# A change to a kernel

A Trainium2 kernel in Tile. Each change is traced through the code before it is run; then its result is given, and at the end why.

## The inputs

From the reference program:

~~~python
D_MODEL = 1024
BATCH = 1
SEQ = 2048
DEPTH = 1
N_META = 16
GRID_W = 64
HEAD_DIM = 64
N_Q_HEADS = 8
N_KV_HEADS = 2
GQA_GROUP = N_Q_HEADS // N_KV_HEADS
ATTN_WIDTH = N_Q_HEADS * HEAD_DIM
KV_WIDTH = N_KV_HEADS * HEAD_DIM
FOURIER_GROUPS = 8
FOURIER_GROUP_DIM = 64
FOURIER_WIDTH = FOURIER_GROUPS * FOURIER_GROUP_DIM
MIX_WIDTH = FOURIER_WIDTH + ATTN_WIDTH
IN_WIDTH = 2 * FOURIER_WIDTH + ATTN_WIDTH + 2 * KV_WIDTH + ATTN_WIDTH
SPLIT_POINTS = (FOURIER_WIDTH, 2 * FOURIER_WIDTH, 2 * FOURIER_WIDTH + ATTN_WIDTH,
                2 * FOURIER_WIDTH + ATTN_WIDTH + KV_WIDTH,
                2 * FOURIER_WIDTH + ATTN_WIDTH + 2 * KV_WIDTH)
Q_BLOCK = 128
ROPE_THETA = 10000.0
AXIS_ROT_DIM = HEAD_DIM // 2
AXIS_N_FREQ = AXIS_ROT_DIM // 2
EPS = 1e-6
CHUNK = 64
QBLK = 128
P_DIM = 256
MLA_HEADS = 8
Q_LORA = 256
KV_LORA = 128
NOPE_D = 64
ROPE_D = 32
V_D = 64
ML_HEADS = 4
ML_HD = 128
ML_W = ML_HEADS * ML_HD
CONV_K = 4
MIX_W = MLA_HEADS * V_D + ML_W
TOP_K = 2
def setup_inputs(seed=0):
    out = dict(first_inputs(seed))
    for name, value in second_inputs(seed + 1).items():
        if name != "x":
            out[name + "_2"] = value
    return out
def setup_inputs(seed=0):
    import zlib
    import numpy as np
    out = dict(_drawn_inputs(seed))
    spreads = {}
    factors = {'b_fmix': 3.063,
     'q_norm_g': 8.0,
     'k_norm_g': 8.0,
     'q_norm_g_2': 5.097,
     'kv_norm_g_2': 4.708,
     'b_igate_2': 64.0,
     'ml_skip_2': 12.637,
     'b_router_group_2': 55.755,
     'b_router_expert_2': 23.401,
     'norm_ple_g_2': 38.911,
     'conv_b_2': 6.967,
     'mh_norm_g_2': 6.497,
     'norm_ffn_g_2': 3.478}
    for name, (base, spread) in spreads.items():
        noise = np.random.default_rng([zlib.crc32(name.encode()), seed]).standard_normal(out[name].shape)
        drawn = base * np.exp(spread * noise) if base else spread * noise
        out[name] = __import__('jax').numpy.asarray(drawn.astype(out[name].dtype))
    for name, factor in factors.items():
        out[name] = (out[name] * factor).astype(out[name].dtype)
    return out
~~~

## The kernel

This version passes the check below. Parts that the changes do not touch are left out, as marked.

~~~python
import itertools
import math
from contextlib import ExitStack
import numpy as np
import concourse.bass as bass
import concourse.tile as tile
from concourse import mybir
from concourse.masks import make_identity
F32 = mybir.dt.float32
F32R = mybir.dt.float32r
BF = mybir.dt.bfloat16
I32 = mybir.dt.int32
# ... lines 13 to 15 left out
PSUM = bass.MemoryType.PSUM
# ... lines 17 to 20 left out
D = 1024
class Env:
    def __init__(self, nc, tc, dram):
        self.nc, self.tc, self.d = nc, tc, dram
        self.side = "left"
    def pool(self, name, bufs, **k):
        k.setdefault("side", self.side)
        return self.tc.tile_pool(name=name, bufs=bufs, reuse_waits="tile", **k)
    def flip(self):
        self.side = "right" if self.side == "left" else "left"
    def beside(self, gen):
        self.flip()
        next(gen)
        self.flip()
# ... lines 35 to 38 left out
    def constants(self, pool):
        nc = self.nc
        self.ident = pool.tile([128, 128], F32, name="ident")
# ... lines 42 to 48 left out
        self.cols = pool.tile([128, 3, 64], F32, name="cols")
# ... lines 50 to 52 left out
def split(e, hi, lo, src, scale=None, eng=None):
    nc = e.nc
    if scale is None:
        nc.scalar.activation(hi, src, AF.Copy)
        (eng or nc.vector).tensor_tensor(lo, src, f32(hi), op=ALU.subtract)
    else:
        nc.scalar.activation(hi, src, AF.Copy, scale=scale)
        nc.vector.scalar_tensor_tensor(lo, src, scale, f32(hi), op0=ALU.mult, op1=ALU.subtract)
# ... lines 61 to 81 left out
    return bass.AP(tensor=ap.tensor, offset=ap.offset, ap=[[0, p], [1, n]])
HEAD = 42
def phase_a(e, beside):
    nc, tc, d = e.nc, e.tc, e.d
    FIN = e.scratch("FIN", [L, 512])
    FG = e.scratch("FG", [512, S])
    AG = e.scratch("AG", [512, S])
# ... lines 89 to 93 left out
    with ExitStack() as st:
        pool = lambda n, b, **k: st.enter_context(e.pool(n, b, **k))
        cst = pool("a_cst", 1)
        wp = pool("a_w", 2)
        ld = pool("a_ld", 2)
# ... lines 99 to 101 left out
        early = st.enter_context(ExitStack())
# ... lines 103 to 106 left out
        gcol = cst.tile([128, 8], F32, name="gcol")
# ... lines 108 to 112 left out
        U = {}
# ... lines 114 to 117 left out
        def prep(t):
            n = NM if t == 16 else 128
            src = d["meta_tokens"] if t == 16 else x[t * 128:(t + 1) * 128, :]
# ... lines 121 to 127 left out
            if t == 16:
                hi, lo = mhi, mlo
            else:
# ... lines 131 to 134 left out
                hi, lo = (u[:, :, c:c + 128] for u in U[t // 4])
# ... lines 136 to 141 left out
        def qk_post(name, p, t, n, r0):
# ... lines 143 to 152 left out
            src = qn
            if t != 16:
# ... lines 155 to 166 left out
                src = t1
            pend.append((name, src, nh, n, r0))
        def qk_store():
            name, src, nh, n, r0 = pend.pop(0)
# ... lines 171 to 182 left out
        for half in range(2):
            toks = list(range(8 * half, 8 * half + 8)) + ([16] if half == 0 else [])
            for ci, (name, c0, cn) in enumerate(chunks):
                whi = wp.tile([128, 8, 512], F32R, name="whi")
                wlo = wp.tile([128, 8, 512], F32R, name="wlo")
                for k in range(8):
                    ws = ld.tile([128, 512], F32, name="ws", bufs=3)
                    nc.sync.dma_start(ws[:, :cn], w_in[k * 128:(k + 1) * 128, c0:c0 + cn])
                    split(e, whi[:, k, :cn], wlo[:, k, :cn], ws[:, :cn], gcol[:, k:k + 1])
                if name in ("fin", "kv", "q"):
                    for i, t in enumerate(toks):
                        n = NM if t == 16 else 128
                        if ci == 0:
                            ahead = toks[i + (2 if half == 0 else 4):][:1]
# ... lines 197 to 200 left out
                        if t == 16:
                            hi, lo = mhi, mlo
                        else:
                            c = (t % 4) * 128
                            hi, lo = (u[:, :, c:c + 128] for u in U[t // 4])
# ... lines 206 to 224 left out
                else:
                    dst = FG if name == "fg" else AG
                    for m in range(4):
                        for q in range(2 * half, 2 * half + 2):
# ... lines 229 to 235 left out
                            hi, lo = U[q]
# ... lines 237 to 243 left out
def rope1_table():
    rows = S // 64
# ... lines 246 to 281 left out
def fourier(e, psum, side):
    nc, d = e.nc, e.d
    FIN = e.scratch("FIN", [L, 512])
    FG = e.scratch("FG", [512, S])
    MIXT = e.scratch("MIXT", [1024, S])
    YD = e.scratch("YD", [22, 48 * 2, 512])
    with ExitStack() as st:
# ... lines 289 to 321 left out
        for c in range(4):
# ... lines 323 to 325 left out
            for k2 in range(22):
# ... lines 327 to 332 left out
                yield
            frf = fr.rearrange("p r a b -> p r (a b)")
            for q in range(4):
# ... lines 336 to 343 left out
                yield
def phase_c(e, side):
    nc, tc, d = e.nc, e.tc, e.d
    AG = e.scratch("AG", [512, S])
# ... lines 348 to 355 left out
    with ExitStack() as st:
        other = "left" if side == "right" else "right"
        near = lambda n, b, **k: st.enter_context(e.pool(n, b, side=other, **k))
        far = lambda n, b, **k: st.enter_context(e.pool(n, b, side=side, **k))
        qp = [far("c_q0", 1)]
        kp = [far("c_k0", 1)]
        ld = far("c_ld", 1)
        hd = far("c_hd", 3)
        pmx = far("c_pmx", 2, space=PSUM)
        K = {}
        Q = {}
        def load_kv(g):
            kh = kp[g].tile([128, L], F32R, name="kh")
            kl = kp[g].tile([65, L], F32R, name="kl")
            for half in range(2):
                kf = ld.tile([128, L // 2], F32, name="kf")
                c = slice(half * (L // 2), (half + 1) * (L // 2))
# ... lines 373 to 377 left out
            vf = ld.tile([128, 17, 64], F32, name="vf")
# ... lines 379 to 382 left out
            for p, sl in ((128, slice(0, 16)), (NM, slice(16, 17))):
# ... lines 384 to 389 left out
        def load_q(u):
            h, b = divmod(u, NB)
            qf = ld.tile([64, QB], F32, name="qf", bufs=2)
# ... lines 393 to 402 left out
        def max_step(u, s):
# ... lines 404 to 407 left out
            if j < 4:
                nc.tensor.matmul(p, t1[:, i * 128:(i + 1) * 128], kh[:, j * 512:(j + 1) * 512], start=True, stop=True)
                nc.vector.reduce_max(mx[:, i, j:j + 1], p, axis=AX.X)
            else:
                nc.tensor.matmul(p[:, :NM], t1[:, i * 128:(i + 1) * 128], kh[:, S:L], start=True, stop=True)
                nc.vector.reduce_max(mx[:, i, j:j + 1], p[:, :NM], axis=AX.X)
        def max_done(u):
            t1, t2, ag, mx = Q[u]
            m = hd.tile([128, 8], F32, name="m")
            nc.vector.reduce_max(m, mx, axis=AX.X)
            return m
        def max_turn(u, m):
            t2 = Q[u][1]
            p = pmx.tile([128, 512], F32, name="pmx")
            nc.tensor.transpose(p[:8, :128], m, e.ident)
# ... lines 423 to 425 left out
        NU = 8 * NB
        load_kv(0)
        load_q(0)
        yield
        for s in range(40):
            max_step(0, s)
            yield
        max_turn(0, max_done(0))
        yield
        qp.append(far("c_q1", 1))
        beside = fourier(e, lambda: pmx.tile([128, 512], F32, name="pmx"), side)
        kp.append(near("c_k1", 1))
        qp.append(near("c_q2", 1))
# ... lines 439 to 445 left out
        def scores(u, i):
# ... lines 447 to 449 left out
            p = pss.tile([128, QB], F32, name="ps")
            for j in range(QB // 512):
                c = slice(j * 512, (j + 1) * 512)
# ... lines 453 to 455 left out
            nc.scalar.activation(pe[:n], p[:n], AF.Exp, scale=0.125)
# ... lines 457 to 461 left out
        def values(u, i, between):
# ... lines 463 to 467 left out
            for j in range(QB // 512):
                if j:
                    between()
                c = slice(j * 512, (j + 1) * 512)
# ... lines 472 to 474 left out
        def finish(u):
# ... lines 476 to 478 left out
            for j, acc in enumerate(A.pop(u)):
# ... lines 480 to 490 left out
        steps = [(u, i) for u in range(NU) for i in range(17)]
        todo = []
        turn = None
        def next_max(i):
            nonlocal turn
            if todo:
                max_step(*todo.pop(0))
                if not todo:
                    turn = i + 1, u + 1, max_done(u + 1)
        for n, (u, i) in enumerate(steps):
# ... lines 501 to 508 left out
            if n >= LAG:
                values(*steps[n - LAG], lambda: next_max(i))
            if turn and i == turn[0]:
                max_turn(*turn[1:])
                turn = None
            next_max(i)
            if i >= 13 or i % 4 == 3:
                next(beside, None)
                if i >= 14:
                    next(beside, None)
        for n in range(len(steps) - LAG, len(steps)):
            values(*steps[n], lambda: None)
        for _ in beside:
            pass
def load_split(*args, **kw):
    g = split_steps(*args, **kw)
    w = next(g)
# ... lines 526 to 553 stand in the diff
        pool = lambda n, b, **k: st.enter_context(e.pool(name + n, b, **k))
        if not early:
            op, wp = pool("o", 2), pool("w", 1)
        stage = pool("st", 2)
        ld = pool("ld", 2)
        mp = [pool("m0", 1)]
        if early:
            wp = pool("w", 1)
        ps = pool("ps", 2, space=PSUM)
        M = {}
        def load(t):
            mf = ld.tile([128, 8, 128], F32, name="mf")
            nc.sync.dma_start(mf, MIX.rearrange("(k p) s -> p k s", p=128)[:, :, t * 128:(t + 1) * 128])
            M[t] = mf
        def halve(t):
            mh = mp[t > 0].tile([128, 8, 128], F32R, name="mh")
            ml = mp[t > 0].tile([128, 8, 128], F32R, name="ml")
            split(e, mh, ml, M.pop(t))
            return mh, ml
        W = []
        for j in range(2):
            W.append(load_split(e, wp, stage, w, 1024, 512, f"w{j}", c0=j * 512))
            if j == 0:
                load(0)
                first = halve(0)
        load(1)
        if early:
            yield
# ... lines 582 to 584 left out
        mp.append(pool("m1", 2))
        xp = pool("x", 2)
# ... lines 587 to 591 left out
        for t in range(16):
            r = slice(t * 128, (t + 1) * 128)
            if t and t + 1 < 16:
                load(t + 1)
            mh, ml = halve(t) if t else first
            xt = xp.tile([128, D], F32, name="xt")
            nc.sync.dma_start(xt, res[r, :])
            p = ps.tile([128, D], F32, name="p")
            for j, (wh, wl) in enumerate(W):
# ... lines 601 to 606 left out
def phase_d(e):
# ... lines 608 to 621 left out
    yield from project_out(e, MIXT, d["w_out"][0], d["x"][0], d["final_g"], "d_", post, False)
def phase_e(e, then):
# ... lines 624 to 633 left out
    with ExitStack() as st:
        pool = lambda n, b, **k: st.enter_context(e.pool(n, b, **k))
        cst = pool("e_cst", 1)
        ld = pool("e_ld", 3)
# ... lines 638 to 641 left out
        wp = pool("e_w", 1)
        pt = pool("e_pt", 2, space=PSUM)
        pm = pool("e_pm", 3, space=PSUM)
        gcol = cst.tile([128, 8], F32, name="gcol")
        nc.sync.dma_start(gcol, d["norm_mix_g_2"][0].rearrange("(k p) -> p k", p=128))
# ... lines 647 to 652 left out
        for k in range(8):
            ws = ld.tile([128, 512], F32, name="ws")
            rows = w_in[k * 128:(k + 1) * 128]
            nc.sync.dma_start(ws[:, :416], rows[:, :416])
            nc.sync.dma_start(ws[:, 416:NT], rows[:, 1440:1448])
            split(e, th[:, k], tl[:, k], ws[:, :NT], gcol[:, k:k + 1])
        fh, fl = load_split(e, wp, ld, w_in, 1024, 1024, "f", gcol, 416)
        U = {}
        GB = 256
# ... lines 662 to 668 left out
        def prep(g):
            hi = ut.tile([128, 8, GB], F32R, name="uhi")
            lo = ut.tile([128, 8, GB], F32R, name="ulo")
            for i in range(GB // 128):
                t = g * (GB // 128) + i
                xt = ld.tile([128, D], F32, name="xt", bufs=2)
# ... lines 675 to 680 left out
                c = slice(i * 128, (i + 1) * 128)
                for j in range(2):
                    p = pt.tile([128, 4, 128], F32, name="pt")
                    for a in range(4):
                        nc.tensor.transpose(p[:, a, :], xt[:, (4 * j + a) * 128:(4 * j + a + 1) * 128], e.ident)
                    split(e, hi[:, 4 * j:4 * j + 4, c], lo[:, 4 * j:4 * j + 4, c], p)
            U[g] = (hi, lo)
        prep(0)
        pend = []
        def tm_store():
            t, cn = pend.pop(0)
            c = slice(t * 128, (t + 1) * 128)
            pp = pt.tile([128, 4, 128], F32, name="pt")
            for a in range(3):
                nc.tensor.transpose(pp[:, a, :], cn[:, a * 128:(a + 1) * 128], e.ident)
            nc.tensor.transpose(pp[:72, 3, :], cn[:, 384:456], e.ident)
# ... lines 697 to 703 left out
        for g in range(NG):
            if g + 1 < NG:
                prep(g + 1)
            else:
                e.beside(then)
            hi, lo = U.pop(g)
            for i in range(GB // 128):
                t = g * (GB // 128) + i
                c = slice(i * 128, (i + 1) * 128)
                p = pm.tile([128, 512], F32, name="pm")
                for k in range(8):
                    mm3(e, p[:, :NT], (hi[:, k, c], lo[:, k, c]), (th[:, k], tl[:, k]), k == 0, k == 7)
# ... lines 716 to 728 left out
                pend.append((t, cn))
                if len(pend) > 1:
                    tm_store()
            s = slice(g * GB, (g + 1) * GB)
# ... lines 733 to 735 left out
            for m in range(8):
                p = pm.tile([128, 512], F32, name="pm")
                c = slice(m * 128, (m + 1) * 128)
                for k in range(8):
                    mm3(e, p[:, :GB], (fh[:, k, c], fl[:, k, c]), (hi[:, k], lo[:, k]), k == 0, k == 7)
                ev = wk.tile([128, GB], F32, name="ev")
                if m < 4:
                    nc.vector.tensor_copy(xm[:, m, 3:], p[:, :GB])
                    nc.sync.dma_start(XM[c, s], xm[:, m, 3:])
                    nc.scalar.activation(ev, xm[:, m, 0:GB], AF.Identity, scale=taps[:, m, 0:1], bias=taps[:, m, 4:5])
# ... lines 746 to 757 left out
def phase_r(e):
    nc, tc, d = e.nc, e.tc, e.d
    CT = e.scratch("CT", [32, S])
    ST = e.scratch("ST", [32, S])
# ... lines 762 to 766 left out
        nc.sync.dma_start(pos, bass.AP(tensor=d["positions_2"].tensor, offset=d["positions_2"].offset, ap=[[0, 16], [256, 8], [1, 256]]))
# ... lines 768 to 790 left out
def phase_f(e, then):
# ... lines 792 to 796 left out
    ST = e.scratch("ST", [32, S])
# ... lines 798 to 802 left out
    GB = 512
    with ExitStack() as st:
        pool = lambda n, b, **k: st.enter_context(e.pool(n, b, **k))
        wp = pool("f_w", 1)
        wsp = pool("f_ws", 1)
        xp = [pool("f_x0", 1)]
        X = {}
        def load(g):
            c = slice(g * GB, (g + 1) * GB)
            xf = xp[0].tile([128, 3, GB], F32, name="xf")
            nc.sync.dma_start(xf[:, 0:2, :], CQN.rearrange("(k p) s -> p k s", p=128)[:, :, c])
            nc.sync.dma_start(xf[:, 2, :], CKN[:, c])
            xh = xp[g % 2].tile([128, 3, GB], F32R, name="xh")
            xl = xp[g % 2].tile([128, 3, GB], F32R, name="xl")
            split(e, xh, xl, xf)
            X[g] = xh, xl
        wq = [wp.tile([128, 2, 8, 128], F32R, name="wqh"), wp.tile([128, 2, 8, 128], F32R, name="wql")]
        wk_ = [wp.tile([128, 512], F32R, name="wkh"), wp.tile([128, 512], F32R, name="wkl")]
        wv = [wp.tile([128, 512], F32R, name="wvh"), wp.tile([128, 512], F32R, name="wvl")]
        for k in range(2):
            ws = wsp.tile([128, 768], F32, name="ws")
# ... lines 824 to 832 left out
        for k in range(2):
            ws = wsp.tile([128, 768], F32, name="ws")
# ... lines 835 to 843 left out
        ld = pool("f_ld", 2)
        wk = pool("f_wk", 2)
        ps = pool("f_ps", 6, space=PSUM)
        e.stage = ld
        for g in range(S // GB):
# ... lines 849 to 872 left out
            rows = lambda T: T.rearrange("(m p) s -> p m s", p=128)[:, :, c]
# ... lines 874 to 900 left out
def phase_g(e, then):
# ... lines 902 to 910 left out
    NU = 8 * NB
# ... lines 912 to 914 left out
    with ExitStack() as st:
# ... lines 916 to 925 left out
        late, early, neg = mrow[:, 0:128], mrow[:, 128:256], mrow[:, 256:320]
# ... lines 927 to 990 left out
        ld = top("g_ld", 1)
# ... lines 992 to 998 left out
        def max_step(u, s):
            i, k0, n, last = s
# ... lines 1001 to 1020 left out
        def scores(u, i):
            ka, kb, vh, vl = K[u // NB]
            t1, t2, t3, mx = Q[u]
            c0 = first_col(u, i)
            k = slice(i * 128, (i + 1) * 128)
            diag = i * 128 >= (u % NB) * QB
            p = pss.tile([128, QB], F32, name="ps")
# ... lines 1028 to 1043 left out
        def values(u, i):
# ... lines 1045 to 1048 left out
            c0 = first_col(u, i)
# ... lines 1050 to 1065 left out
        LEAD = 22
        REST = 20
        steps = [(u, i) for u in range(NU) for i in range(nkt(u))]
        queue = [(u, s) for u in range(NU) for s in max_steps(u)]
        beside = mlstm(e, top, lambda: pmx.tile([128, 512], F32, name="pmx"), len(steps) + LEAD - REST)
# ... lines 1071 to 1080 left out
        for n in range(-LEAD, len(steps) + LAG):
# ... lines 1082 to 1091 left out
            if beside and next(beside, True):
                beside = None
# ... lines 1094 to 1098 left out
NC = S // CL
def gates(e, pool):
# ... lines 1101 to 1106 left out
    ps = pool("hg_ps", 1, space=PSUM)
# ... lines 1108 to 1164 left out
    nc.scalar.activation(y, cm, AF.Exp, scale=-1.0, bias=mp)
# ... lines 1166 to 1175 left out
def mlstm(e, pool, psum, steps):
# ... lines 1177 to 1185 left out
    xp = pool("h_x", 3)
# ... lines 1187 to 1204 left out
    def load(x):
        ci, h0 = x
        t0 = ci * CL
        xm = xp.tile([128, 2, CL], F32, name="xm")
        xc = xp.tile([128, 2, CL], F32, name="xc")
        for T, w in ((XM, xm), (XC, xc)):
            nc.sync.dma_start(w, T[h0 * 128:(h0 + 2) * 128].rearrange("(h p) s -> p h s", p=128)[:, :, t0:t0 + CL])
        negm = xp.tile([128, 2, CL], F32, name="negm", bufs=2)
        wint = xp.tile([128, 2, CL], F32, name="wint", bufs=2)
        for T, w in ((MR, negm), (WI, wint)):
            nc.sync.dma_start(w, bass.AP(tensor=T.tensor, offset=T.offset + (h0 * NC + ci) * CL, ap=[[0, 128], [NC * CL, 2], [1, CL]]))
        R[x] = (xc, xm, negm, wint)
# ... lines 1217 to 1239 left out
    def turn(x):
        ci, h0 = x
        xc, xm, w, qs, ks, qw = R[x]
        p = pj()
        for i in range(2):
            nc.tensor.matmul(p[:, 0, i], xm[:, i], wm[:, 2, h0 + i, :], start=True, stop=True)
        for i in range(2):
            nc.tensor.transpose(p[:, 1, i], ks[:, i], e.ident)
        v1 = wk.tile([128, 2, 130], F32, name="v1")
        nc.gpsimd.memset(v1[:, :, 128:130], 1.0)
        nc.scalar.activation(v1[:, :, :128], p[:, 0], AF.Copy)
        kw = wk.tile([128, 2, CL], F32, name="kw")
        c = h0 * NC + ci
        ws = e.cols[:, 1, c:c + NC + 1:NC]
        V.tensor_mul(kw, p[:, 1], ws[:, :, None].to_broadcast([128, 2, CL]))
        R[x] = (xc, w, qs, ks, qw, v1, kw)
# ... lines 1256 to 1328 left out
    stages = (load, decay, project, turn, weigh, combine, divide, update, spread, norm, gate)
    after = (0, 3, 6, 8, 10, 12, 13, 14, 15, 17, 19)
    items = [(ci, h0) for ci in range(NC) for h0 in (0, 2)]
    plan = {}
    for k, x in enumerate(items):
        for f, a in zip(stages, after):
            plan.setdefault(k * (steps - 21) // len(items) + a, []).append((f, x))
    for n in range(max(plan) + 1):
        for f, x in plan.get(n, []):
            f(x)
        yield
def phase_i(e, route):
# ... lines 1341 to 1347 left out
    def post(wk, sm, pt, gb):
# ... lines 1349 to 1353 left out
        split(e, wr[:, :, :36], wr[:, :, 64:100], wf)
# ... lines 1355 to 1357 left out
        HH, HT = {}, {}
        e.psum = lambda: pt.tile([128, 4, 128], F32, name="pt").rearrange("p a b -> p (a b)")
        def turn(t):
            if t % 2 == 0:
                HT[0] = [wk.tile([128, 8, 256], F32R, name="hT" + n, bufs=1) for n in "hl"]
            h = HH.pop(t)
            c = slice((t % 2) * 128, (t % 2) * 128 + 128)
            for j in range(2):
                p = pt.tile([128, 4, 128], F32, name="pt")
                for i in range(4):
                    k = 4 * j + i
                    nc.tensor.transpose(p[:, i, :], h[:, k * 128:(k + 1) * 128], e.ident)
                split(e, HT[0][0][:, 4 * j:4 * j + 4, c], HT[0][1][:, 4 * j:4 * j + 4, c], p)
        def logits(t):
            hi, lo = HT[0]
            p = pt.tile([128, 4, 128], F32, name="pt").rearrange("p a b -> p (a b)")[:, :256]
            for k in range(8):
                full = lambda: nc.tensor.matmul(p[:100], wr[:, k], hi[:, k], start=k == 0, stop=k == 7)
                part = lambda: nc.tensor.matmul(p[:36], wr[:, k, :36], lo[:, k], start=False, stop=False)
# ... lines 1377 to 1382 left out
        def run(t, r, y):
# ... lines 1384 to 1392 left out
            if t > 0:
                turn(t - 1)
            if t and t % 2 == 0:
                logits(t - 2)
            if t in (1, 8, 16):
                e.beside(route)
        return run
    yield from project_out(e, MIX2, d["w_o_2"][0], X1, d["norm_ffn_g_2"], "i_", post, True)
def phase_j(e, keep):
# ... lines 1402 to 1405 left out
    T = 8
    pers = keep.enter_context(tc.tile_pool(name="pers", bufs=1, side=e.side))
# ... lines 1408 to 1411 left out
    e.tok = pers.tile([128, 2, 32], I32, name="tok")
    e.dst = pers.tile([128, 2, 32], I32, name="dst")
    e.tok2 = pers.tile([128, 16], I32, name="tok2")
    e.cnt = pers.tile([128, 32], F32, name="cnt")
    with ExitStack() as st:
        pool = lambda n, b, **k: st.enter_context(e.pool(n, b, **k))
        sb = pool("j_sb", 1)
        wk = pool("j_wk", 4)
        ps = pool("j_ps", 1, space=PSUM)
        f = lambda name, *shape, dt=F32: sb.tile([128] + list(shape), dt, name=name)
# ... lines 1422 to 1431 left out
        U = f("U", 128, dt=BF)
        nc.gpsimd.memset(U, 1.0)
        nc.gpsimd.affine_select(out=U, in_=U, pattern=[[1, 128]], compare_op=ALU.is_gt, fill=0.0, base=0, channel_multiplier=-1)
        on = f("on", 128, dt=BF)
        nc.gpsimd.memset(on, 1.0)
        def first_max(x, n, name):
            m = f(name + "m", T)
            V.reduce_max(m, x, axis=AX.X)
# ... lines 1440 to 1445 left out
            V.tensor_reduce(i, q, axis=AX.X, op=ALU.min)
# ... lines 1447 to 1452 left out
        pl = [ps.tile([128, 64], F32, name=f"pl{q}") for q in range(2)]
# ... lines 1454 to 1456 left out
        yield
        for half in range(2):
            ht = slice(half * T, (half + 1) * T)
# ... lines 1460 to 1462 left out
            for t in range(T):
                nc.tensor.transpose(p[:, t, :], lt[:36, t * 128:(t + 1) * 128], e.ident[:36, :36])
# ... lines 1465 to 1472 left out
            V.reduce_sum(gs, gx, axis=AX.X)
# ... lines 1474 to 1494 left out
            for s, i in enumerate((i1, i2)):
# ... lines 1496 to 1512 left out
            V.reduce_sum(e.rank[:, ht], pr, axis=AX.X)
# ... lines 1514 to 1521 left out
                    nc.tensor.matmul(pl[j], ro[:, j * 128:(j + 1) * 128], rhs[:, t, s], start=half == 0 and n == 0, stop=half == 1 and n == 2 * T - 1)
            if half == 0:
                yield
        v = f("v", 2, 2, 32)
        for j in range(2):
            V.tensor_copy(v[:, j], pl[j].rearrange("p (q c) -> p q c", q=2))
        list_indices(e, sb, v, e.tok, e.dst)
# ... lines 1529 to 1556 stand in the diff
                q = pm.tile([128, 512], F32, name="q", bufs=2)
# ... lines 1558 to 1566 stand in the diff
    a = sb.tile([128, 2, n], F32, name="li_a")
    z = sb.tile([128, 2, n], F32, name="li_z")
    ti = sb.tile([128, 2, n], I32, name="li_t")
    V.scalar_tensor_tensor(a, v[:, :, 0], 64.0, v[:, :, 1], op0=ALU.mult, op1=ALU.add)
    V.tensor_scalar(z, a, 0.0, 8192.0, op0=ALU.is_equal, op1=ALU.mult)
    V.tensor_scalar(a, a, -1.0, None, op0=ALU.add)
    V.tensor_add(z, z, a)
    V.tensor_copy(dst, z)
    V.tensor_scalar(a, a, 0.0, None, op0=ALU.max)
    V.tensor_copy(ti, a)
    V.tensor_scalar(tok, ti, 1, None, op0=ALU.arith_shift_right)
KW = 2
def phase_k(e, last):
    nc, tc, d = e.nc, e.tc, e.d
    HF = e.scratch("HF", [S, D])
    Y = e.scratch("Y", [2 * S, D])
    with ExitStack() as st:
# ... lines 1584 to 1621 stand in the diff
            nc.gpsimd.indirect_dma_start(out=xr, out_offset=None, in_=HF, in_offset=bass.IndirectOffsetOnAxis(ap=tok, axis=0))
            return xr
        def scatter(y, dst):
            nc.gpsimd.indirect_dma_start(out=Y, out_offset=bass.IndirectOffsetOnAxis(ap=dst, axis=0), in_=y, in_offset=None,
                                         bounds_check=2 * S - 1, oob_is_err=False)
        def turn(xr, hi, lo):
            for j in range(2):
                p = pt.tile([128, 4, 128], F32, name="pt")
                for i in range(4):
                    k = 4 * j + i
                    nc.tensor.transpose(p[:, i, :], xr[:, k * 128:(k + 1) * 128], e.ident)
                split(e, hi(j), lo(j), p)
        def tiles1():
            return [xp.tile([128, 8, 128], F32R, name="x" + h) for h in "hl"]
        def turn1(xr, x):
            turn(xr, lambda j: x[0][:, 4 * j:4 * j + 4], lambda j: x[1][:, 4 * j:4 * j + 4])
        def turn2(xr, x2):
            for j in range(2):
                p = pt.tile([128, 4, 128], F32, name="pt")
                for i in range(4):
                    k = 4 * j + i
                    nc.tensor.transpose(p[:, i, :], xr[:, k * 128:(k + 1) * 128], e.ident)
                pv = p.rearrange("p i (e c) -> p i e c", e=2)
                h, l = (x2[:, 4 * j:4 * j + 4, :, q, :] for q in range(2))
                split(e, h, l, pv)
        def tile_s():
            return op.tile([128, 256], F32, name="sg")
        def hidden(w, x, sg, beside=lambda k: None):
            g = pg.tile([128, 512], F32, name="g1")
            for k in range(8):
                mm3(e, g, (x[0][:, k], x[1][:, k]), (w[0][:, k], w[1][:, k]), k == 0, k == 7)
                beside(k)
            nc.scalar.activation(sg, g[:, :256], AF.Silu)
            nc.vector.tensor_mul(sg, sg, g[:, 256:])
        def both(out, x, hi, lo, start, stop):
            full = lambda: nc.tensor.matmul(out, x.rearrange("p q c -> p (q c)"), hi, start=start, stop=stop)
            part = lambda: nc.tensor.matmul(out[0:64], x[:, 0], lo, start=False, stop=False)
            for f in (part, full) if stop else (full, part):
                f()
        def hidden2(w, x2, i):
            g = pg.tile([128, 512], F32, name="g2")
            for k in range(8):
                both(g, x2[:, k, i], w[0][:, k], w[1][:, k], k == 0, k == 7)
            t = op.tile([64, 512], F32, name="t2", bufs=1)
            nc.scalar.activation(t, g[64:128], AF.Copy)
            nc.vector.tensor_add(t, t, g[0:64])
            sg = op.tile([64, 256], F32, name="sg2")
            nc.scalar.activation(sg, t[:, :256], AF.Silu)
            nc.vector.tensor_mul(sg, sg, t[:, 256:])
            return sg
        def out_a(sg):
            p = pt.tile([128, 4, 128], F32, name="pt")
            for i in range(2):
                nc.tensor.transpose(p[:, i, :], sg[:, i * 128:(i + 1) * 128], e.ident)
            a = [op.tile([128, 2, 128], F32R, name="a" + n) for n in "hl"]
            split(e, a[0], a[1], p[:, 0:2])
            return a
        def out_b(w, a, dst):
            yp = py.tile([128, D], F32, name="py")
            for j in range(2):
                c = slice(j * 512, (j + 1) * 512)
                for k in range(2):
                    mm3(e, yp[:, c], (a[0][:, k], a[1][:, k]), (w[0][:, k, c], w[1][:, k, c]), k == 0, k == 1)
            y = op.tile([128, D], F32, name="y")
            nc.scalar.activation(y[:, :512], yp[:, :512], AF.Copy)
            nc.vector.tensor_copy(y[:, 512:], yp[:, 512:])
            scatter(y, dst)
        def out2_a(sg):
            p = pt.tile([128, 4, 128], F32, name="pt")
            for i in range(2):
                nc.tensor.transpose(p[:, i, :64], sg[:, i * 128:(i + 1) * 128], e.ident[:64, :64])
            a = op.tile([128, 2, 2, 64], F32R, name="a2")
            split(e, a[:, :, 0], a[:, :, 1], p[:, 0:2, :64])
            return a
        def out2_b(w, a, dst):
            yp = py.tile([128, D], F32, name="py")
            for j in range(2):
                c = slice(j * 512, (j + 1) * 512)
                for k in range(2):
                    both(yp[:, c], a[:, k], w[0][:, k, c], w[1][:, k, c], k == 0, k == 1)
            y = op.tile([64, D], F32, name="y2", bufs=1)
            nc.scalar.activation(y, yp[64:128], AF.Copy)
            nc.vector.tensor_add(y, y, yp[0:64])
            scatter(y, dst)
# ... lines 1706 to 1713 stand in the diff
        turn2(gather(e.tok2[:, 0:1], "xr2", 1), x2)
        G = {1: gather(e.tok[:, 0, 1:2], "xr")}
        RT = e.scratch("RT", [256])
        nc.sync.dma_start(RT.rearrange("(o n) -> o n", o=1), e.iota[0:1, :])
        nb = sb.tile([1, 65], I32, name="nb")
        nf = sb.tile([1, 65], F32, name="nf")
        nc.vector.tensor_scalar(nf[:, :32], e.cnt[0:1, :], 63.0, None, op0=ALU.add)
        nc.vector.reduce_max(nf[:, 32:33], nf[:, :32], axis=AX.X)
# ... lines 1722 to 1725 left out
        with tc.If(most > 1):
            with tc.For_i(0, 32) as x:
                n = nc.values_load(nb[0:1, bass.ds(x, 1)], min_val=0, max_val=17)
                with tc.For_i(1, n) as j:
                    xj = sb.tile([128, 2], F32, name="xj")
                    for i, r in enumerate((x, j)):
                        a = RT[bass.ds(r, 1)]
                        nc.sync.dma_start(xj[:, i:i + 1], bass.AP(tensor=a.tensor, offset=a.offset, ap=[[0, 128], [1, 1]]))
# ... lines 1734 to 1742 left out
                    for i in range(32):
                        ro = xp.tile([128, 128], BF, name="ro")
                        nc.vector.tensor_scalar(ro, e.iota[:, :128], rj[:, i:i + 1], None, op0=ALU.is_equal)
                        nc.tensor.matmul(p[:, 0, :2], ro, rhs[:, i], start=i == 0, stop=i == 31)
                    v = sb.tile([128, 2, 2, 1], F32, name="v")
                    nc.vector.tensor_copy(v[:, 0, :, 0], p[:, 0, :2])
                    nc.vector.tensor_copy(v[:, 1, :, 0], p[:, 0, :2])
# ... lines 1750 to 1770 stand in the diff
                if k == TURN and x < 31:
                    turn1(G[x + 1], X[x + 1])
                if k == OUT2 and second:
                    a2.append(out2_a(sg2))
# ... lines 1775 to 1810 stand in the diff
    WT = e.scratch("WT", [S, 2])
    PP = e.scratch("PP", [S, D])
    out = d["out"]
# ... lines 1814 to 1827 stand in the diff
        nc.sync.dma_start(wt, WT.rearrange("(t p) c -> p t c", p=128))
        x0 = pool("l_x0", 1)
        XT, HT = {}, {}
# ... lines 1831 to 1837 stand in the diff
        pt = pool("l_pt", 2, space=PSUM)
        pm = pool("l_pm", 1, space=PSUM)
        def head(t):
            r = slice(t * 128, (t + 1) * 128)
            x = XT.pop(t, None)
            if x is None:
                x = ld.tile([128, D], F32, name="x", bufs=4)
                (nc.gpsimd if t < 4 else nc.sync).dma_start(x, X2[r, :])
            yy = ld.tile([128, 2, D], F32, name="yy")
# ... lines 1847 to 1855 left out
        def turn(t, j):
            x = XT[t][0]
            if j == 0:
                HT[t] = [wk.tile([128, 8, 128], F32R, name=n) for n in ("hh", "hl")]
            hh, hl = HT[t]
            p = pt.tile([128, 4, 128], F32, name="pt")
            for i in range(4):
                k = 4 * j + i
                nc.tensor.transpose(p[:, i, :], x[:, k * 128:(k + 1) * 128], e.ident)
            split(e, hh[:, 4 * j:4 * j + 4], hl[:, 4 * j:4 * j + 4], p)
        for t in range(2):
            head(t)
        for j in range(2):
            turn(0, j)
        for t in range(16):
            r = slice(t * 128, (t + 1) * 128)
            hh, hl = HT.pop(t)
            x, rs = XT.pop(t)
            pp = ld.tile([128, D], F32, name="pp")
            (nc.gpsimd if t < 2 else nc.sync).dma_start(pp, PP[r, :])
            pg = pm.tile([128, D], F32, name="pg", bufs=2)
            for j in range(2):
                if t + 1 < 16:
                    turn(t + 1, j)
                o = slice(j * 512, (j + 1) * 512)
                for k in range(8):
                    mm3(e, pg[:, o], (hh[:, k], hl[:, k]), (wg[0][:, k, o], wg[1][:, k, o]), k == 0, k == 7)
            if t + 2 < 16:
                head(t + 2)
            sg = wk.tile([128, D], F32, name="sg")
            nc.scalar.activation(sg, pg, AF.Sigmoid, scale=rs)
            nc.vector.tensor_mul(sg, sg, pp)
            nc.gpsimd.tensor_tensor(sg, sg, x, op=ALU.add)
            ss = sm.tile([128, 1], F32, name="ss")
            junk = wk.tile([128, D], BF, name="junk", bufs=1)
            nc.scalar.activation(junk, sg, AF.Square, accum_out=ss)
            rstd_pow(e, ss, D)
            nc.vector.scalar_tensor_tensor(sg, sg, ss, gb, op0=ALU.mult, op1=ALU.mult)
            nc.sync.dma_start(out[0, r, :], sg)
LATE = 11
def body(e):
    tc = e.tc
    with tc.tile_pool(name="consts", bufs=1) as cp:
        e.constants(cp)
        e.flip()
        phase_r(e)
        e.flip()
        attention = phase_c(e, "left" if e.side == "right" else "right")
        phase_a(e, attention)
        e.flip()
        for _ in attention:
            pass
        for _ in phase_d(e):
            pass
        e.flip()
        with ExitStack() as st:
            route = phase_j(e, st)
            out = phase_i(e, route)
            latent = phase_g(e, out)
            heads = phase_f(e, latent)
            phase_e(e, heads)
            for rest in (heads, latent, out):
                e.flip()
# ... lines 1919 to 1933 stand in the diff
                pass
            e.flip()
            for _ in last:
                pass
def shape_constants():
    m1, m2, m3 = fourier_tables()
    return {"rope1": rope1_table(), "dft1": m1, "dft2": m2, "dft3": m3,
            "freq": np.repeat(np.array(FREQ, np.float32), 8)[:, None].copy()}
def kernel(**inputs):
# ... lines 1943 to 1946 left out
    for name, a in list(inputs.items()) + list(shape_constants().items()):
        a = np.ascontiguousarray(np.asarray(a))
        arrays["in_" + name] = a
        dram[name] = nc.dram_tensor("in_" + name, list(a.shape), mybir.dt.from_np(a.dtype), kind="ExternalInput").ap()
# ... lines 1951 to 1955 left out
~~~

## The check

Each version is built for the chip and then run in the instruction-level simulator with its race detector on. The run must end, and the outputs must be finite and agree with the reference within bounds. A version can fail by a data race, a semaphore race, a deadlock, NaN or inf, wrong values, a read of memory that it has not written, or a refusal by the build. The simulator fills memory that was never written with NaN and refuses most reads of bytes that still belong to an earlier tile. Tile gives a tile its slot at its first write; tiles of one tag take their slots in the order in which the code first writes them, while other ready work may be reordered; a deadlock over slots is found when the kernel is built.

## Change 1, to the kernel above

~~~diff
--- before.py
+++ after.py
@@ -526,28 +526,35 @@
     for _ in g:
         pass
     return w
-def split_steps(e, pool, stage, src, rows, cols, name, scale=None, c0=0, step=512, bufs=None, stage_name="ws", eng=None, ahead=0):
+def split_steps(e, pool, stage, src, rows, cols, name, scale=None, c0=0, step=512, bufs=None, stage_name="ws", eng=None):
     nc = e.nc
     nk = rows // 128
     hi = pool.tile([128, nk, cols], F32R, name=name + "h")
     lo = pool.tile([128, nk, cols], F32R, name=name + "l")
-    parts = [(k, c, min(step, cols - c)) for c in range(0, cols, step) for k in range(nk)]
-    staged = []
-    def load():
-        k, c, n = parts[len(staged)]
-        ws = stage.tile([128, step], F32, name=stage_name, bufs=bufs)
-        nc.sync.dma_start(ws[:, :n], src[k * 128:(k + 1) * 128, c0 + c:c0 + c + n])
-        staged.append(ws[:, :n])
-    for _ in range(ahead):
-        load()
     yield hi, lo
-    for i, (k, c, n) in enumerate(parts):
-        if len(staged) == i:
-            load()
-        split(e, hi[:, k, c:c + n], lo[:, k, c:c + n], staged[i], None if scale is None else scale[:, k:k + 1], eng)
-        if ahead and len(staged) < len(parts):
-            load()
-        yield
+    for c in range(0, cols, step):
+        n = min(step, cols - c)
+        for k in range(nk):
+            ws = stage.tile([128, step], F32, name=stage_name, bufs=bufs)
+            nc.sync.dma_start(ws[:, :n], src[k * 128:(k + 1) * 128, c0 + c:c0 + c + n])
+            split(e, hi[:, k, c:c + n], lo[:, k, c:c + n], ws[:, :n], None if scale is None else scale[:, k:k + 1], eng)
+            yield
+def load_raw(e, pool, src, rows, cols, name):
+    w = pool.tile([128, rows // 128, cols], F32, name=name)
+    n = max(1, 2048 // cols)
+    for k in range(0, rows // 128, n):
+        e.nc.sync.dma_start(w[:, k:k + n], src.rearrange("(k p) c -> p k c", p=128)[:, k:k + n])
+    return w
+def split_raw(e, pool, raw, name, scale=None, step=512):
+    nk, cols = raw.shape[1:]
+    hi = pool.tile([128, nk, cols], F32R, name=name + "h")
+    lo = pool.tile([128, nk, cols], F32R, name=name + "l")
+    yield hi, lo
+    for c in range(0, cols, step):
+        c = slice(c, c + step)
+        for k in range(nk):
+            split(e, hi[:, k, c], lo[:, k, c], raw[:, k, c], None if scale is None else scale[:, k:k + 1])
+            yield
 def project_out(e, MIX, w, res, g, name, post, early):
     nc, tc, d = e.nc, e.tc, e.d
     with ExitStack() as st:
@@ -1529,28 +1536,35 @@
         V.tensor_copy(e.tok2[0:64], e.tok[0:64, 1, 0:32:2])
         V.tensor_copy(e.tok2[64:128], e.tok[64:128, 1, 1:32:2])
         yield
-def embed(e, tiles, side):
+def load_embed(e, pool, tiles):
+    w = load_raw(e, pool, e.d["w_ple_2"][0], 256, 1024, "wq")
+    x = pool.tile([128, len(tiles), 256], F32, name="xq")
+    e.nc.sync.dma_start(x, e.d["p_2"][0, 0, tiles.start * 128:tiles.stop * 128].rearrange("(t p) c -> p t c", p=128))
+    return w, x
+def embed(e, tiles, loaded, side):
     with ExitStack() as st:
         pool = lambda n, b, **k: st.enter_context(e.pool(n, b, **k))
         nc, d = e.nc, e.d
         PP = e.scratch("PP", [S, D])
         wp = pool("m_w", 1)
-        ld = pool("m_ld", 3)
         wk = pool("m_wk", 2)
         pt = pool("m_pt", 2, space=PSUM, side=side)
         pm = pool("m_pm", 1, space=PSUM, side=side)
-        w = load_split(e, wp, ld, d["w_ple_2"][0], 256, 1024, "wq")
-        yield
-        def tile_of(t):
-            r = slice(t * 128, (t + 1) * 128)
-            x = ld.tile([128, 256], F32, name="x")
-            nc.sync.dma_start(x, d["p_2"][0, 0, r, :])
+        parts = split_raw(e, wp, loaded[0], "wq")
+        w = next(parts)
+        def turn(t):
             p = pt.tile([128, 2, 128], F32, name="pt")
             for i in range(2):
-                nc.tensor.transpose(p[:, i, :], x[:, i * 128:(i + 1) * 128], e.ident)
+                nc.tensor.transpose(p[:, i, :], loaded[1][:, t - tiles.start, i * 128:(i + 1) * 128], e.ident)
             h = wk.tile([128, 2, 128], F32R, name="h")
             l = wk.tile([128, 2, 128], F32R, name="l")
             split(e, h, l, p)
+            return h, l
+        x = turn(tiles[0])
+        for _ in parts:
+            pass
+        for t in tiles:
+            (h, l), x = x, turn(t + 1) if t + 1 in tiles else None
             y = wk.tile([128, D], F32, name="y")
             for j in range(2):
                 o = slice(j * 512, (j + 1) * 512)
@@ -1558,9 +1572,8 @@
                 for k in range(2):
                     mm3(e, q, (h[:, k], l[:, k]), (w[0][:, k, o], w[1][:, k, o]), k == 0, k == 1)
                 nc.scalar.activation(y[:, o], q, AF.Copy)
-            nc.sync.dma_start(PP[r, :], y)
-        for t in tiles:
-            tile_of(t)
+            nc.sync.dma_start(PP[t * 128:(t + 1) * 128, :], y)
+            yield
 def list_indices(e, sb, v, tok, dst):
     V = e.nc.vector
     n = v.shape[3]
@@ -1584,38 +1597,38 @@
         pool = lambda n, b, **k: st.enter_context(e.pool(n, b, **k))
         early = st.enter_context(ExitStack())
         far = lambda n, b: st.enter_context(e.pool(n, b, side="left" if e.side == "right" else "right"))
-        slots = [(early.enter_context(e.pool("k_w0", 1)), far("k_d0", 1))]
-        stg = early.enter_context(e.pool("k_st", 10))
-        slots.append((far("k_w1", 1), far("k_d1", 1)))
+        slots = [early.enter_context(e.pool("k_w0", 1)), far("k_w1", 1)]
+        W, WD = ([[p.tile([128, k, c], F32R, name=n + h) for h in "hl"] for p in ps]
+                 for n, k, c, ps in (("g", 8, 512, slots), ("d", 2, 1024, slots[1:] * 2)))
+        stg = early.enter_context(e.pool("k_sg", 4))
+        std = far("k_sd", 1)
         op = far("k_y", 2)
         xp = far("k_x", 2)
         sb = far("k_sb", 1)
         pt = pool("k_pt", 2, space=PSUM)
         pg = pool("k_pg", 1, space=PSUM)
         py = pool("k_py", 2, space=PSUM)
-        def stage(x, late=None):
-            w = []
-            for name, k, c in (("w_gate_e_2", 4, 256), ("w_up_e_2", 4, 256), ("w_down_e_2", 1, 1024)):
-                for h in range(2):
-                    s = late[h] if late and k == 1 else stg.tile([128, k, c], F32, name="s")
-                    nc.sync.dma_start(s, x(d[name][0]).rearrange("(k p) c -> p k c", p=128)[:, h * k:(h + 1) * k])
-                    w.append(s)
-            return w
-        def tiles(slot, which):
-            shape = ([128, 8, 512], [128, 2, 1024])[which]
-            return [slots[slot][which].tile(shape, F32R, name="gd"[which] + h) for h in "hl"]
+        def load_in(x):
+            s = [stg.tile([128, 8, 256], F32, name="sg") for _ in range(2)]
+            for to, name in zip(s, ("w_gate_e_2", "w_up_e_2")):
+                nc.sync.dma_start(to, x(d[name][0]).rearrange("(k p) c -> p k c", p=128))
+            return s
+        def load_down(x):
+            s = std.tile([128, 2, 1024], F32, name="sd")
+            nc.sync.dma_start(s, x(d["w_down_e_2"][0]).rearrange("(k p) c -> p k c", p=128))
+            return s
         def split_in(w, s):
             for i in range(2):
+                c = slice(i * 256, i * 256 + 256)
                 for k in range(0, 8, KW):
-                    c, f = slice(i * 256, i * 256 + 256), s[2 * i + k // 4][:, k % 4:k % 4 + KW]
                     k = slice(k, k + KW)
-                    split(e, w[0][:, k, c], w[1][:, k, c], f)
+                    split(e, w[0][:, k, c], w[1][:, k, c], s[i][:, k])
                     yield
         def split_down(w, s):
             for k in range(2):
                 for c in range(0, 1024, 512):
                     c = slice(c, c + 512)
-                    split(e, w[0][:, k, c], w[1][:, k, c], s[4 + k][:, 0, c], eng=nc.gpsimd)
+                    split(e, w[0][:, k, c], w[1][:, k, c], s[:, k, c], eng=nc.gpsimd)
                     yield
         def gather(tok, name, bufs=2):
             xr = xp.tile([128, D], F32, name=name, bufs=bufs)
@@ -1706,8 +1719,9 @@
         def all_of(g):
             for _ in g:
                 pass
-        ST = {0: stage(lambda t: t[0])}
-        W, WD, SG = {0: tiles(0, 0)}, {}, {}
+        SG = {}
+        ST, SD = {0: load_in(lambda t: t[0])}, {0: load_down(lambda t: t[0])}
+        ST[1] = load_in(lambda t: t[1])
         all_of(split_in(W[0], ST[0]))
         X, x2 = {0: tiles1()}, xp.tile([128, 8, 2, 2, 64], F32R, name="x2", bufs=1)
         turn1(gather(e.tok[:, 0, 0:1], "xr"), X[0])
@@ -1750,21 +1764,23 @@
                     tok = sb.tile([128, 2, 1], I32, name="tok")
                     dst = sb.tile([128, 2, 1], I32, name="dst")
                     list_indices(e, sb, v, tok, dst)
-                    sj = stage(lambda t: t[bass.ds(x, 1)].rearrange("o r c -> (o r) c"))
-                    wj, dj, tj, gj = tiles(1, 0), tiles(1, 1), tiles1(), tile_s()
-                    all_of(split_in(wj, sj))
-                    all_of(split_down(dj, sj))
+                    this = lambda t: t[bass.ds(x, 1)].rearrange("o r c -> (o r) c")
+                    all_of(split_in(W[1], load_in(this)))
+                    for k, s in enumerate((xp.tile([128, D], F32, name="xr"), xp.tile([128, D], F32, name="xr"))):
+                        nc.sync.dma_start(s, this(d["w_down_e_2"][0])[k * 128:(k + 1) * 128, :])
+                        split(e, WD[1][0][:, k], WD[1][1][:, k], s, eng=nc.gpsimd)
+                    tj, gj = tiles1(), tile_s()
                     turn1(gather(tok[:, 0], "xr"), tj)
-                    hidden(wj, tj, gj)
-                    out_b(dj, out_a(gj), dst[:, 0])
+                    hidden(W[1], tj, gj)
+                    out_b(WD[1], out_a(gj), dst[:, 0])
         def block(x, second):
-            steps = itertools.chain(split_down(WD[x], ST[x]), split_in(W[x + 1], ST[x + 1]) if x < 31 else ())
+            steps = itertools.chain(split_down(WD[x % 2], SD[x]), split_in(W[(x + 1) % 2], ST[x + 1]) if x < 31 else ())
             parts = lambda n: [next(steps, None) for _ in range(n)]
             if x:
                 a = out_a(SG[x - 1])
             parts(2)
             if second:
-                sg2 = hidden2(W[x], x2, x % 2)
+                sg2 = hidden2(W[x % 2], x2, x % 2)
                 parts(2)
             a2 = []
             def beside(k):
@@ -1775,36 +1791,37 @@
                 if k == TURN2 and x % 2 == 1 and x < 31:
                     turn2(G2[x // 2 + 1], x2)
                 parts(1)
-            hidden(W[x], X[x], SG[x], beside)
+            hidden(W[x % 2], X[x], SG[x], beside)
             if x:
-                out_b(WD[x - 1], a, e.dst[:, 0, x - 1:x])
+                out_b(WD[(x - 1) % 2], a, e.dst[:, 0, x - 1:x])
             parts(16)
             if second:
-                out2_b(WD[x], a2[0], e.dst[0:64, 1, x:x + 1])
+                out2_b(WD[x % 2], a2[0], e.dst[0:64, 1, x:x + 1])
             if x == 31:
-                out_b(WD[x], out_a(SG[x]), e.dst[:, 0, x:x + 1])
+                out_b(WD[x % 2], out_a(SG[x]), e.dst[:, 0, x:x + 1])
         G2 = {}
         for x in range(32):
-            if x < 31:
-                late = [xp.tile([128, 1, D], F32, name=n, bufs=b) for n, b in (("xr", 2), ("xr2", 1))] if x == 30 else None
-                ST[x + 1] = stage(lambda t: t[x + 1], late)
-                W[x + 1], X[x + 1] = tiles((x + 1) % 2, 0), tiles1()
-            else:
-                early.close()
-                next(last)
+            if x + 2 < 32:
+                ST[x + 2] = load_in(lambda t: t[x + 2])
+            if x + 1 < 32:
+                SD[x + 1] = load_down(lambda t: t[x + 1])
             if x + 2 < 32:
                 G[x + 2] = gather(e.tok[:, 0, x + 2:x + 3], "xr")
                 if x % 2 == 0:
                     G2[x // 2 + 1] = gather(e.tok2[:, x // 2 + 1:x // 2 + 2], "xr2", 1)
-            WD[x], SG[x] = tiles(x % 2, 1), tile_s()
+            if x < 31:
+                X[x + 1] = tiles1()
+            else:
+                early.close()
+                next(last)
+            SG[x] = tile_s()
             n = nc.values_load(nb[0:1, 33 + x:34 + x], min_val=0, max_val=33)
             with tc.If(n > 1) as full:
                 block(x, True)
             with full.Else():
                 block(x, False)
 TURN, OUT2, TURN2 = 2, 6, 4
-AHEAD = 4
-def phase_l(e):
+def phase_l(e, tiles):
     nc, tc, d = e.nc, e.tc, e.d
     X2 = e.scratch("X2", [S, D])
     Y = e.scratch("Y", [2 * S, D])
@@ -1814,14 +1831,11 @@
     with ExitStack() as st:
         pool = lambda n, b, **k: st.enter_context(e.pool(n, b, **k))
         wp = pool("l_w", 1)
-        stg = pool("l_st", AHEAD)
+        e.late = load_embed(e, wp, tiles)
         gcol = wp.tile([128, 8], F32, name="gcol")
         nc.sync.dma_start(gcol, d["norm_ple_g_2"][0].rearrange("(k p) -> p k", p=128))
-        parts = split_steps(e, wp, stg, d["w_ple_gate_2"][0], 1024, 1024, "wg", gcol, ahead=AHEAD)
-        wg = next(parts)
+        raw = load_raw(e, wp, d["w_ple_gate_2"][0], 1024, 1024, "wg")
         yield
-        for _ in parts:
-            pass
         gb = wp.tile([128, D], F32, name="gb")
         nc.sync.dma_start(gb, bcast_row(d["final_norm_g_2"], 128, D))
         wt = wp.tile([128, 16, 2], F32, name="wt")
@@ -1831,7 +1845,10 @@
         for t in range(2):
             XT[t] = x0.tile([128, D], F32, name=f"x{t}")
             nc.sync.dma_start(XT[t], X2[t * 128:(t + 1) * 128, :])
-        yield
+        parts = split_raw(e, pool("l_s", 1), raw, "wg", gcol)
+        wg = next(parts)
+        for _ in parts:
+            yield
         ld = pool("l_ld", 2)
         wk = pool("l_wk", 2)
         sm = pool("l_sm", 4)
@@ -1919,15 +1936,18 @@
                 for _ in rest:
                     pass
             e.flip()
-            for _ in embed(e, range(0, LATE), "right"):
-                pass
+            with e.pool("m_ld", 1) as ld:
+                for _ in embed(e, range(0, LATE), load_embed(e, ld, range(0, LATE)), "right"):
+                    pass
             for _ in route:
                 pass
             e.flip()
-            last = phase_l(e)
+            last = phase_l(e, range(LATE, 16))
             phase_k(e, last)
-            rest = embed(e, range(LATE, 16), "left")
-            e.beside(rest)
+            e.flip()
+            rest = embed(e, range(LATE, 16), e.late, "left")
+            next(rest)
+            e.flip()
             next(last)
             e.flip()
             for _ in rest:
~~~

### Trace

1. The hunks, in diff order.
 - `split_steps` loses `ahead` and loads each staged piece just before its split. `load_raw` and `split_raw` are new.
 - `embed` takes preloaded `wq` and `xq`, loses pool `m_ld`, turns one tile ahead and yields once per tile.
 - `phase_k` pools: `k_d0`, `k_d1` and `k_st` (10 bufs) go. `W` and `WD` are created once from `k_w0`/`k_w1`. `k_sg` (4 bufs) and `k_sd` (1 buf) are new.
 - The start of `phase_k` loads `ST[0]`, `SD[0]` and `ST[1]`.
 - The dynamic loop writes `W[1]` and `WD[1]`, and stages the down weights through tag `xr`.
 - `block` indexes by `x % 2`. The main loop loads `ST[x+2]` and `SD[x+1]`.
 - `phase_l` holds raw weights and the late embed inputs, and `body` changes its generator order.

2. `split_steps`. The only printed caller that passed `ahead` was `phase_l`, which now uses `split_raw`. The new loop runs c outer and k inner, the order that `parts` had. Each `ws` is written by its DMA and then read by its split. This closes.

3. `load_raw`. For 256 x 1024, n = 2, so one DMA fills `w[:, 0:2]`. For 1024 x 1024, n = 2 and k = 0, 2, 4, 6 fill all 8 blocks. `raw.shape[1:]` gives (2, 1024) and (8, 1024). With step 512 both column halves are split for every k. Every byte read has been written.

4. `embed`. For `range(0, 11)`, `turn(0)` reads `loaded[1][:, 0]`. Trip t = 5 turns tile 6. At t = 10, `11 in tiles` is false, so x becomes None and is not unpacked again. The conditional binds only to the second member of the right-hand pair, so `(h, l), x = x, ...` unpacks the old pair. For `range(11, 16)`, `t - tiles.start` runs 0 to 4 in `xq` of shape [128, 5, 256]. Tags `h` and `l` have 2 slots for two live tiles. Is a PP row missed before `phase_l` reads it? `next(rest)` does tile 11 and `for _ in rest` does the others. This closes.

5. `e.late`. It is set when `next(last)` runs at x = 31, after `early.close()`. `body` reads it after `phase_k` returns, so the name exists. `phase_l` then holds 32 KiB of `wg`, 8 KiB of `wq` and 5 KiB of `xq`. The early side released 32 KiB of `k_w0` and 32 KiB of `k_sg`, so growth raises no alarm there.

6. `W`. The comprehension gives `W[0]` from `k_w0` and `W[1]` from `k_w1`, names `gh` and `gl`. These are different pools, so they have different slots. Does closing `early` at x = 31 cut off a read of `W[0]`? Block 31 reads `W[31 % 2]`, which is `W[1]`, and the `x < 31` test skips the next split. The last read of `W[0]` is in block 30. This closes.

7. `WD`. The pool list is `slots[1:] * 2`, and `slots[1:]` is `[k_w1]`, so the list is `[k_w1, k_w1]`. `WD[0]` is `dh`, `dl` from `k_w1`, and `WD[1]` is again `dh`, `dl` from `k_w1`. The pool is `far("k_w1", 1)`, and `p.tile([128, k, c], F32R, name=n + h)` passes no `bufs`. Do the two pairs share a slot? The kernel rotates tiles by name everywhere, as with `name="pt"` bound to both `p` and `pp` in `phase_e`. `dh` therefore has one 8 KiB slot for two tile objects, and so has `dl`. The old code had separate pools `k_d0` and `k_d1`.

8. Lifetimes of those two objects.
 - First write of `WD[1]`: `split(e, WD[1][0][:, k], WD[1][1][:, k], s, eng=nc.gpsimd)`, under `tc.If(most > 1)`. The code is built whatever `most` is at run time.
 - First write of `WD[0]`: block 0, in `split_down(WD[x % 2], SD[x])`.
 - Later uses of `WD[1]`: block 1 writes it by `split_down`, and block 2 reads it by `out_b(WD[(x - 1) % 2], ...)`. This repeats up to block 31, whose `out_b(WD[x % 2], out_a(SG[x]), ...)` is its last.
 - Later uses of `WD[0]`: blocks 0, 1, 2 and so on, until block 31's `out_b(WD[(x - 1) % 2], ...)` reads what block 30 wrote.

9. Slots by hand. The `If` body writes `WD[1]`, which takes the only `dh` slot. A tile's release waits for all its accessors, and the last accessor of `WD[1]` is in block 31. Block 0 writes `WD[0]` and needs that slot. Block 31 comes after block 0 through a chain of `tc.If` units. Their data also chain: block 31's `hidden` reads `W[1]`, which block 30 splits, and so back to block 0. `WD[0]` waits for the release of `WD[1]`, which waits for block 31, which waits for block 0, which contains the write of `WD[0]`. This is a cycle.

10. Does another order of first writes escape it? If `WD[0]` took the slot first, its release would need block 31's read. `WD[1]` is written in block 1, whose result block 2 needs. The cycle closes that way as well. Interleaved use of two live tiles on one slot has no valid schedule.

11. `k_sd`, one buffer, tag `sd`. `SD[0]` is loaded before the loop. At x = 0, `SD[x + 1] = load_down(...)` writes a new `sd`, while `SD[0]` is first read in block 0, after it. The DMA must wait for reads that lie inside the following `tc.If`. If the scheduler keeps the DMA in front of that unit, this is a second cycle. If it may move the DMA behind the unit, only overlap is lost. The printed lines do not decide which.

12. `k_sg`, 4 buffers. At trip x, `ST[x+1]` holds 2 slots and `ST[x+2]` takes 2. `ST[x]` was split in block x-1. At x = 0, `ST[0]` was split by `all_of`. In the dynamic loop `ST[1]` holds 2 and `load_in(this)` takes 2. This closes.

13. Tag `xr` in the dynamic loop has 2 slots, one held by `G[1]`. The first staged half takes the other slot and is read by its split. The second half is first written after that, and the gather follows. Slots are taken at first write, so one free slot is enough. The GpSimd subtraction reads SBUF only, so the PSUM rule in the Trainium skill's "GPSIMD Engine Reference" is kept.

14. Weighing. Steps 7 to 10 give a cycle over the single `dh`/`dl` slot that holds in every order. The build meets it before anything runs. Step 11 is a possible second cycle of the same kind. The embed and `phase_l` changes show no fault. The forecast is a slot deadlock found when the kernel is built.

Verdict before the run: it deadlocks (chance of passing: 5 in 100).

### Result

The version deadlocked.

~~~text
DeadlockException: Deadlock detected!
Tile xr2_29756 (needed by I-29759, InstDMACopy from kernel.py::1635) is waiting for a slot of tag 'xr2' (without tag= or offset=, a tile's tag is its name) of pool 'k_x' (bufs=1); all of that tag's slots are held by xr2_29268.
Tile xr_29176 (needed by I-28993, BassTileConditionalBlock from kernel.py::1740) is waiting for a slot of tag 'xr' (without tag= or offset=, a tile's tag is its name) of pool 'k_x' (bufs=2); only 1 of that tag's slots is held (by xr_28967), but this control-flow block can't start until as many are free as its body uses.
Tile sd_29262 (needed by I-29263, InstDMACopy from kernel.py::1618) is waiting for a slot of tag 'sd' (without tag= or offset=, a tile's tag is its name) of pool 'k_sd' (bufs=1); all of that tag's slots are held by sd_28906.
If the tiles on a line above must be live at the same time, raise bufs= for their tag or give some of them another tag.
  line 1972, in kernel: with tile.TileContext(nc) as tc:
~~~

## Trying a fix

The 'xr' line names the circular wait: tile xr_29176, needed by the conditional block at 1740, finds one of two slots held by xr_28967. That is `G[1]`, gathered before `tc.If(most > 1)` and read only by block 0's `turn1`. The change added two 'xr' staging halves beside the gather, so the body wants both slots. Block 0 follows, because both write `W[1]`. Step 13 missed that this control-flow block must find both its 'xr' slots free at its start. The 'sd' and 'xr2' waits look downstream: their holders are read in blocks 0 and 1. A repair needs staging room that nothing holds there; 'y' has two slots of equal size, and `G[1]` stays early. Steps 7 to 10's 'dh'/'dl' sharing is a hidden second cycle, so those tiles need separate tags.

~~~diff
--- before.py
+++ after.py
@@ -1599,5 +1599,5 @@
         far = lambda n, b: st.enter_context(e.pool(n, b, side="left" if e.side == "right" else "right"))
         slots = [early.enter_context(e.pool("k_w0", 1)), far("k_w1", 1)]
-        W, WD = ([[p.tile([128, k, c], F32R, name=n + h) for h in "hl"] for p in ps]
+        W, WD = ([[p.tile([128, k, c], F32R, name=f"{n}{h}{i}") for h in "hl"] for i, p in enumerate(ps)]
                  for n, k, c, ps in (("g", 8, 512, slots), ("d", 2, 1024, slots[1:] * 2)))
         stg = early.enter_context(e.pool("k_sg", 4))
@@ -1767,5 +1767,5 @@
                     this = lambda t: t[bass.ds(x, 1)].rearrange("o r c -> (o r) c")
                     all_of(split_in(W[1], load_in(this)))
-                    for k, s in enumerate((xp.tile([128, D], F32, name="xr"), xp.tile([128, D], F32, name="xr"))):
+                    for k, s in enumerate((op.tile([128, D], F32, name="y"), op.tile([128, D], F32, name="y"))):
                         nc.sync.dma_start(s, this(d["w_down_e_2"][0])[k * 128:(k + 1) * 128, :])
                         split(e, WD[1][0][:, k], WD[1][1][:, k], s, eng=nc.gpsimd)
~~~

The body then needs one 'xr' slot beside `G[1]`, and both 'y' slots are free before block 0. The names give `WD[0]` and `WD[1]` their own slots, adding 16 KiB. Weights and staging come to 136 KiB, equal to the old pools' 136 KiB. The single 'sd' slot should clear once block 0 has read `SD[0]`. The remaining risks are tiles first written inside the dynamic loop and the later memory layout; a pass is likelier than not. Chance of passing: 77 in 100.

The patched version passed the check.

The pass confirms that the two edits together clear the deadlock, though the patched version was not run on a chip. It cures the fault and keeps the early gather of `G[1]`. The down halves now share the 2 `y` slots with the result tile of `out_b`, so that tile waits for a half's split. The load of `SD[1]` still stands before block 0 in the code, so the `sd` wait was no cycle of its own. Neither edit was run alone.

## Why change 1 failed

The rule that decides is the message's, for a block that first writes all its tiles of a tag in its own body: such a control-flow block starts only when as many slots of that tag are free as its body uses, so a tile loaded before it and read only after it counts against the body. Before the change the body took one `xr`, for its gather, and staged its weights through `k_st`. `WD` tiles came from `k_d0` and `k_d1`.

The second fault's rule is that, without `tag=` or `offset=`, a tile's tag is its name, within its pool. Two tiles cannot share one slot when the one that holds it is still to be used after work that needs the other.

On a chip. The build stops while the instructions are being ordered, so no program exists and nothing reaches a chip.

The trace in hindsight. The forecast of a slot deadlock was right. Its leading cause was not the reported one: steps 7 to 10 rest on the shared `dh`/`dl` slot, which the message does not list. By the code those tiles do share one slot; the patched version separates them, and that fault alone was not run.

Step 13 is false where it says "Slots are taken at first write, so one free slot is enough": the block has to find all the `xr` slots that its body uses free before it starts.

Step 11 left `sd` open. The patched version keeps that order of the lines and passes, so the wait only followed from the stopped block. Step 14's "The build meets it before anything runs" is unsupported for `dh`: the reported stop comes before the body that first writes `WD[1]`.

To carry over. When a change adds tiles of a shared tag inside a `tc.If` or loop body that first writes all its tiles of that tag, count all the slots that body uses against those free before it starts, with tiles loaded earlier and still to be read after it counted as not free. When tiles move into one pool, check that tiles live together have different tags, or that their shared tag has a slot for each.
